# A change to a kernel

A Trainium2 kernel in raw Bass. Each change is traced through the code before it is run; then its result is given, and at the end why.

## The inputs

From the reference program:

~~~python
D_MODEL = 1024
BATCH = 1
SEQ = 512
DEPTH = 2
GRID_W = 64
CTX_LEN = 256
Q_BLOCK = 128
ROPE_BASE = 10000.0
EPS = 1e-6
NEG_INF = -1e30
MLA_HEADS = 8
MLA_Q_RANK = 256
MLA_KV_RANK = 128
MLA_NOPE = 64
MLA_ROPE = 32
MLA_V = 64
SWA_HEADS = 8
SWA_KV_HEADS = 2
SWA_DIM = 64
SWA_WINDOW = 128
NA_HEADS = 8
NA_DIM = 64
NA_KH = 8
NA_KW = 16
GQA_HEADS = 4
GQA_KV_HEADS = 2
GQA_DIM = 128
D_FF = 2816
CONV_W = 3
EVEN_MLA_IN = MLA_Q_RANK + MLA_KV_RANK + MLA_ROPE
EVEN_SWA_IN = (SWA_HEADS + 2 * SWA_KV_HEADS) * SWA_DIM
EVEN_IN = EVEN_MLA_IN + EVEN_SWA_IN
EVEN_MIX = MLA_HEADS * MLA_V + SWA_HEADS * SWA_DIM
ODD_NA_IN = 3 * NA_HEADS * NA_DIM
ODD_GQA_IN = (GQA_HEADS + 2 * GQA_KV_HEADS) * GQA_DIM
ODD_IN = ODD_NA_IN + ODD_GQA_IN
ODD_MIX = NA_HEADS * NA_DIM + GQA_HEADS * GQA_DIM
kernel_name = 'hybrid_mla_swa_natten_gqa_convffn_prefix'
~~~

The reference program's inputs, by name, type and shape:

~~~text
x: float32 [1, 512, 1024]
c: float32 [1, 1024]
ctx: float32 [1, 256, 1024]
c_ctx: float32 [1024]
ada_w: float32 [2, 1024, 6144]
ada_b: float32 [2, 6144]
pre_mix_g: float32 [2, 1024]
post_mix_g: float32 [2, 1024]
pre_ffn_g: float32 [2, 1024]
post_ffn_g: float32 [2, 1024]
ffn_up: float32 [2, 1024, 5632]
ffn_conv_w: float32 [2, 3, 2816]
ffn_conv_b: float32 [2, 2816]
ffn_down: float32 [2, 2816, 1024]
even_w_in: float32 [1, 1024, 1184]
even_w_out: float32 [1, 1024, 1024]
mla_q_norm_g: float32 [1, 256]
mla_w_uq: float32 [1, 256, 768]
mla_kv_norm_g: float32 [1, 128]
mla_w_ukv: float32 [1, 128, 1024]
swa_sink: float32 [1, 8]
odd_w_in: float32 [1, 1024, 2560]
odd_w_out: float32 [1, 1024, 1024]
na_rpb: float32 [1, 8, 15, 31]
gqa_q_g: float32 [1, 128]
gqa_k_g: float32 [1, 128]
~~~

## The kernel

This version passes the check below. Parts that the changes do not touch are left out, as marked.

~~~python
import math
from contextlib import ExitStack
import concourse.bass as bass
import numpy as np
from concourse import mybir
P = 128
D = 1024
LAT, CTX = 512, 256
ROWS = LAT + CTX
LT, NT = LAT // P, ROWS // P
KC = D // P
GRID_W = 64
EPS = 1e-6
NEG = -1e30
Q_RANK, KV_RANK, ROPE_D, NOPE = 256, 128, 32, 64
MLA_IN = Q_RANK + KV_RANK + ROPE_D
MLA_D = NOPE + ROPE_D
EVEN_IN, ODD_IN = 1184, 2560
FF = 2816
FT = FF // P
ADA_COLS = 256
ADA_UNITS = 6 * D // ADA_COLS
# ... lines 23 to 33 left out
def run_loop(eng, first, last, body, chain=None, growth=0):
    if last <= first:
        return
    if last == first + 1:
        body(first)
        return
    with eng.Fori(first, last) as i:
        if chain is not None:
            start = chain.n
            chain.term = (i - first) * growth if growth else 0
        body(i)
        if chain is not None:
            assert chain.n - start == growth, (chain.n - start, growth)
            chain.term, chain.n = 0, start + growth * (last - first)
class Attention:
    def __init__(self, name, heads, d, dv, units, mix_chunk, banded=False, bias=None, sink=False):
# ... lines 50 to 54 left out
        self.full = units == NT
# ... lines 56 to 73 left out
        self.q_rounds = [[0, 1, 2], [3, 4, 5]] if self.full else [[0, 1], [2, 3]]
# ... lines 75 to 78 left out
        self.acols = ROWS if self.full else LAT
        self.prep_at = 1 if self.full else 0
# ... lines 81 to 92 left out
def build(nc, I, C, out):
# ... lines 94 to 105 left out
    with ctx:
# ... lines 107 to 110 left out
        G_EL, Y_EL = FT * ROWS, NT * D
# ... lines 112 to 120 left out
        conv = sb("conv", [P, 2, FT, 4])
# ... lines 122 to 137 left out
        G = arena[:, 0:G_EL].rearrange("p (t r) -> p t r", t=FT)
# ... lines 139 to 178 left out
        mla_in = [plain(MLA_IN) for _ in range(NT)]
# ... lines 180 to 222 left out
        IN_CHUNKS = [[(0, MLA_IN, range(NT)), (MLA_IN, 512, range(NT)), (MLA_IN + 512, 256, range(NT))],
# ... lines 224 to 230 left out
        CONSTS += [(g_mla[:, 0:Q_RANK], I["mla_q_norm_g"].to_broadcast([P, Q_RANK])),
                   (g_mla[:, Q_RANK:], I["mla_kv_norm_g"].to_broadcast([P, KV_RANK])),
                   (g_gqa[:, 0, :], I["gqa_q_g"].to_broadcast([P, P])),
                   (g_gqa[:, 1, :], I["gqa_k_g"].to_broadcast([P, P])),
                   (sinks[:, :], I["swa_sink"].to_broadcast([P, 8]))]
# ... lines 236 to 243 left out
        PHASES = [
            ("ada", dict(t=ADA_FIRST)),
            ("norm0", norm_growth(NT, 0, 1, 2)),
# ... lines 247 to 251 left out
            ("up0", dict(t=ADA_UNITS, mm=2 * FT, w=FT, f=FT)),
            ("down0", dict(mm=FT * N0, w=FT, ev=2 * N0, g=FT)),
# ... lines 254 to 258 left out
            ("up1", dict(mm=2 * FT, w=FT, f=FT)),
            ("down1", dict(mm=2 * FT // 2 * N1, w=FT, ev=2 * N1, g=FT)),
# ... lines 261 to 272 left out
        def ada_round(layer, g):
            if layer == 0:
                return g if g < ADA_FIRST else base("in0", "t") + ADA_IN0[g - ADA_FIRST]
            return base("up0", "t") + g
# ... lines 277 to 286 left out
        NORMS = {
            "norm0": (None, (0, 1), (0, 0), None, ("pre_mix_g", 0), None, None),
# ... lines 289 to 293 left out
        NORM_TILES = {"norm0": NT, "norm1": N0, "norm2": NT, "norm3": N1, "norm4": N1}
        NORM_STREAMS = {"norm0": 2, "norm1": 2, "norm2": 2, "norm3": 1, "norm4": 1}
        def x_source(name, t):
            k = NORMS[name][5]
            if k is None:
                return I["x"][0, t * P:(t + 1) * P, :] if t < LT else I["ctx"][0, (t - LT) * P:(t - LT + 1) * P, :]
# ... lines 300 to 303 left out
        def _(sp):
            def raw_free(u):
                at_least(sp, w_lo_done, u - 1)
            def k_unit(u, w, k0, kn, c0, cn):
                raw_free(u)
                v = w.rearrange("(k p) c -> p k c", p=P)
                dst = w_raw[:, u % 2, 0:kn * cn].rearrange("p (k c) -> p k c", c=cn)
                if kn == 1:
                    for a, b in ((0, cn // 2), (cn // 2, cn)):
                        sp.dma_start(dst[:, 0, a:b], v[:, k0, c0 + a:c0 + b]).then_inc(w_in[u % 2], 16)
                else:
                    for a, b in ((0, kn // 2), (kn // 2, kn)):
                        sp.dma_start(dst[:, a:b, :], v[:, k0 + a:k0 + b, c0:c0 + cn]).then_inc(w_in[u % 2], 16)
            def up_unit(layer, t, slot):
                v = I["ffn_up"][layer].rearrange("(k p) c -> p k c", p=P)
                for half in range(2):
                    dst = w_raw[:, slot, half * 1024:(half + 1) * 1024].rearrange("p (k c) -> p k c", k=KC)
                    sp.dma_start(dst, v[:, :, ds(up_cols(t, half), P)]).then_inc(w_in[slot], 16)
            def down_unit(layer, k, half, slot):
                for j in range(2):
                    src = I["ffn_down"][layer][ds((k + j) * P, P), half * 512:(half + 1) * 512]
                    sp.dma_start(w_raw[:, slot, j * 512:(j + 1) * 512], src).then_inc(w_in[slot], 16)
            def ada_unit(layer, g, slot):
                v = I["ada_w"][layer].rearrange("(k p) c -> p k c", p=P)
                sp.dma_start(ada_raw[:, slot], v[:, :, ds(g * ADA_COLS, ADA_COLS)]).then_inc(ada_in[slot], 16)
                b = I["ada_b"][layer:layer + 1, ds(g * ADA_COLS, ADA_COLS)]
                sp.dma_start(ada_bias[:, slot], b.to_broadcast([2, ADA_COLS])).then_inc(ada_in[slot], 16)
            def mod_loads(name):
                gate, scale, shift = NORMS[name][:3]
                last = {"norm0": 8, "norm1": 24, "norm2": 32, "norm3": 48, "norm4": 48}[name]
                for s in range(2):
                    sp.wait_ge(ada_out[s], 16 * last // 2)
                for m, lc in enumerate((gate, scale, shift)):
                    if lc is None:
                        continue
                    for v in range(NORM_STREAMS[name]):
                        src = mods[lc[0], v:v + 1, lc[1] * D:(lc[1] + 1) * D]
                        sp.dma_start(mod_row[m][v], src.to_broadcast([P, D])).then_inc(mod_in, 16)
            def gain_loads(name):
                post, pre = NORMS[name][3:5]
                for n, g in enumerate((post, pre)):
                    if g is not None:
                        src = I[g[0]][g[1]:g[1] + 1, :]
                        sp.dma_start(h_tok[n], src.to_broadcast([P, D])).then_inc(gain_in, 16)
            def x_moves(name, tiles):
                T, st = NORM_TILES[name], NORMS[name][6]
                for t in tiles:
                    if t < 2 and NORMS[name][5] is not None:
                        for s in range(2):
                            sp.wait_ge(x_st[s], 16 * base(name, "xs") // 2)
                    if t >= 2 and NORMS[name][0] is None:
                        sp.wait_ge(h_scaled, base(name, "h") + t - 1)
                    elif t >= 2:
                        sp.wait_ge(x_added, base(name, "y") + t - 1)
                        q = t - 2
                        dst = out[0, q * P:(q + 1) * P, :] if st == "out" else xs[st][q * P:(q + 1) * P, :]
                        sp.dma_start(dst, x_new[q % 2]).then_inc(x_st[q % 2], 16)
                    if t < T:
                        sp.dma_start(x_in[t % 2], x_source(name, t)).then_inc(x_ld[t % 2], 16)
            def head_loads(name, a, before):
                def rows(src, c, n, tiles=NT):
                    return src[0:tiles * P, ds(c, n)].rearrange("(t p) c -> p t c", p=P)
                def load(h, s):
                    def put(dst, src):
                        sp.dma_start(dst, src).then_inc(head_in[s], 16)
# ... lines 369 to 376 left out
                    elif a.name == "swa":
                        kv = (h // 4) * 64 if isinstance(h, int) else h * 0
                        put(q, rows(proj[0], h * 64 + MLA_IN, 64))
                        put(k, rows(proj[0], kv + MLA_IN + 512, 64))
                        put(v, rows(proj[0], kv + MLA_IN + 640, 64))
# ... lines 382 to 386 left out
                            src = toeplitz[ds(h * 15 + (1 - rl), NA_ROWS),
                                           GRID_W - 1:GRID_W - 1 + GRID_W * (TZ_W - 1)]\
                                .rearrange("r (c x) -> c r x", x=TZ_W - 1)[:, :, 0:GRID_W]
                            dst = na_bias[s][rl * GRID_W:(rl + 1) * GRID_W, :].rearrange("p (r c) -> p r c", c=GRID_W)
                            put(dst, src)
                    else:
                        put(q, rows(proj[1], h * P + 1536, P, LT))
                        kv = (h // 2) * P
                        put(k, rows(proj[1], kv + 2048, P))
                        put(v, rows(proj[1], kv + 2048 + 256, P))
                for h in range(2):
                    if before is not None:
                        pn, pa = before
                        hp = pa.heads - 2 + h
                        sp.wait_ge(t_free, base(pn, "t") + pa.prep_end(hp))
                        sp.wait_ge(v_split, base(pn, "hd") + hp + 1)
                    load(h, h)
                def pair(i):
                    for s in range(2):
                        h = i * 2 + s
                        waits = [(t_free, a.prep_end(h - 2) + base(name, "t")),
                                 (v_split, h + (base(name, "hd") - 1))]
                        if a.bias == "na":
                            waits.append((mx_done, (h - 1) * a.nu + base(name, "s")))
                        wait_apart(sp, *waits)
                        load(h, s)
                if a.name in ("swa", "gqa"):
                    for i in range(1, a.pairs):
                        pair(i)
                else:
                    pair(1)
                    run_loop(sp, 2, a.pairs, pair)
            for g in range(ADA_FIRST):
                if g >= 2:
                    sp.wait_ge(t_free, ada_round(0, g - 2) + 1)
# ... lines 422 to 432 stand in the diff
            units += [(I["even_w_out"][0], 4 * n, 4, c, 512) for c in (0, 512) for n in range(2)]
            for n in range(8):
                for g in range(ADA_FIRST + 2 * n, ADA_FIRST + 2 * n + 2):
                    sp.wait_ge(t_free, ada_round(0, g - 2) + 1)
                    ada_unit(0, g, g % 2)
                k_unit(n + 2, *units[n + 2])
            for u in (10, 11):
                k_unit(u, *units[u])
            for layer in range(2):
                names = [("mla", "swa"), ("na", "gqa")][layer]
                nm, nf = ("norm1", "norm2") if layer == 0 else ("norm3", "norm4")
                if layer == 0:
                    stages_stored(sp, base("mla", "st"))
                    sp.wait_ge(kpe_out, 16 * NT)
                else:
                    stages_stored(sp, base("in1", "st") + LT + 2 * NT)
                    sp.wait_ge(tz_out, 16)
                head_loads(names[0], ATT[layer][0], None)
                if layer == 1:
                    stages_stored(sp, base("na", "st"))
                head_loads(names[1], ATT[layer][1], (names[0], ATT[layer][0]))
                sp.wait_ge(o_lo, OL0 + base(nm, "hd"))
                mod_loads(nm)
                gain_loads(nm)
                x_moves(nm, range(2))
                up, w_up, w_down = f"up{layer}", base(f"up{layer}", "w"), base(f"down{layer}", "w")
                for t in range(2):
                    raw_free(w_up + t)
                    up_unit(layer, t, t)
                x_moves(nm, range(2, ROWT[layer] + 2))
                if layer == 0:
                    sp.wait_ge(x_added, base(nm, "y") + NT)
                    for g in range(2):
                        ada_unit(1, g, g)
                def up_trip(i):
                    for k in range(2):
                        wait_apart(sp, (w_lo_done, i * 2 + (w_up + 2 + k - 1)))
                        up_unit(layer, i * 2 + (k + 2), k)
                        if layer == 0:
                            wait_apart(sp, (t_free, i * 2 + (base(up, "t") + k + 1)))
                            ada_unit(1, i * 2 + (k + 2), k)
                run_loop(sp, 0, FT // 2 - 1, up_trip)
                for half in range(2):
                    w0 = w_down + half * (FT // 2)
                    def down_trip(i):
                        for k in range(2):
                            wait_apart(sp, (w_lo_done, i * 2 + (w0 + k - 1)))
                            down_unit(layer, i * 4 + 2 * k, half, (w0 + k) % 2)
                    down_trip(0)
                    if layer == half == 0:
# ... lines 483 to 489 stand in the diff
                mod_loads(nf)
                if layer == 0:
                    w_in1 = base("in1", "w")
                    units = [(I["odd_w_in"][0], 4 * n, 4, c, cn) for c, cn, _ in IN_CHUNKS[1] for n in range(2)]
                    units += [(I["odd_w_out"][0], 4 * n, 4, c, 512) for c in (0, 512) for n in range(2)]
                    for n in range(2):
                        k_unit(w_in1 + n, *units[n])
                sp.wait_ge(g_lo, base(f"down{layer}", "g") + FT)
                gain_loads(nf)
                x_moves(nf, range(2))
                if layer == 0:
                    k_unit(w_in1 + 2, *units[2])
                x_moves(nf, range(2, NORM_TILES[nf] + 2))
                if layer == 0:
                    for n in range(3, len(units)):
                        k_unit(w_in1 + n, *units[n])
        @block.tensor
        def _(pe):
            mm = nc.tensor.matmul
            def three(out_, s_hi, s_lo, m_hi, m_lo, start=True, stop=True):
                mm(out_, s_hi, m_hi, start=start, stop=False)
                mm(out_, s_hi, m_lo, start=False, stop=False)
                return mm(out_, s_lo, m_hi, start=False, stop=stop)
            def ring_free(r):
                at_least(pe, t_free, r - 1)
            def ada_mm(use, r, slot, inc=None):
                ring_free(r)
                pe.wait_ge(ada_in[slot], use * 32)
                o = bank(6 + slot, ADA_COLS)[0:2, :]
                for k in range(KC):
                    last = mm(o, silu[:, k, :], ada_raw[:, slot, k, :], start=k == 0, stop=k == KC - 1)
                last.then_inc(t_done, 1)
            def ada_across(r, slot, count):
                ring_free(r)
                pe.wait_ge(ada_summed, count)
# ... lines 525 to 580 left out
            def in_projection(layer):
# ... lines 582 to 585 left out
                for ci, (c0, cn, tiles) in enumerate(IN_CHUNKS[layer]):
                    for n in range(2):
# ... lines 588 to 598 left out
                        if layer == 0:
                            for v in range(0 if u == 1 else u, u + 1):
                                for k in range(2):
                                    g = ADA_FIRST + 2 * v + k
                                    ada_mm(g // 2 + 1, ada_round(0, g), k)
# ... lines 604 to 607 left out
                if layer == 0:
                    pe.wait_ge(t_free, t0 + 14)
                    for kn, k0, n in ((2, 0, 384), (1, 2, 512)):
# ... lines 611 to 624 left out
                        for k in range(2):
                            g = ADA_FIRST + 2 * u + k
                            ada_mm(g // 2 + 1, ada_round(0, g), k)
                        u += 1
            def attention(name, a):
# ... lines 630 to 656 left out
                def pv(h, s, j):
                    chunks = [c for rnd in a.units[j][3] for c in rnd]
                    t = a.units[j][0]
                    b = 4 if a.full else 4 + s
# ... lines 661 to 665 left out
                def step(i, s, j, last_pair, first=False):
                    h = i * 2 + s
                    last_head = last_pair and s == 1
                    unit = h * a.nu + (S0 + j)
                    j2, s2, h2 = j + 2, s, h
                    if j2 >= a.nu:
                        j2, s2, h2 = j2 - a.nu, 1 - s, h + 1
                    if not (last_head and s2 != s):
                        if j2 == 0:
                            pe.wait_ge(t_free, a.prep_end(h2) + T0)
                        pe.wait_ge(exp_done, unit + 1)
                        scores(h2, s2, j2)
                    pe.wait_ge(p_scaled, unit + 1)
                    probs_t(h, j, last_head)
                    if not first:
                        pj, p_s, ph = (j - 1, s, h) if j else (a.nu - 1, 1 - s, h - 1)
                        pv_of(ph, p_s, pj, last_head and j > 0)
                    n = 2 * (j - a.prep_at)
                    if n in (0, 2) and not last_head:
                        if n == 0:
                            wait_head(i, s)
                        prep(h + 1, 1 - s, (n, n + 1))
# ... lines 688 to 693 left out
                def pv_of(h, s, j, last_head):
                    pe.wait_ge(t_free, a.unit_round(h, j, last_head) + (T0 + a.unit_rounds[j]))
                    if j == 0:
                        pe.wait_ge(v_split, h + (H0 + 1))
                        pe.wait_ge(o_lo, h + (H0 + OL0 - (0 if a.full else 1)))
# ... lines 699 to 707 left out
                step(0, 0, 0, False, first=True)
                def body(i):
                    for s in range(2):
                        for j in range(a.nu):
                            if s or j:
                                step(i, s, j, False)
                    step(i + 1, 0, 0, False)
                run_loop(pe, 0, a.pairs - 1, body)
                i = a.pairs - 1
                for s in range(2):
                    for j in range(a.nu):
                        if s or j:
                            step(i, s, j, True)
# ... lines 721 to 734 left out
            def feed_up(layer):
                name = f"up{layer}"
                F0, U0, full = base(name, "f"), base(name, "w"), layer == 0
                pe.wait_ge(t_free, base(name, "t"))
                pe.wait_ge(acc_evac, base(name, "ev"))
                def product(half, slot):
                    b = 3 * slot
                    wh = w_hi[:, slot, half * 1024:(half + 1) * 1024].rearrange("p (k c) -> p k c", k=KC)
                    wl = w_lo[:, slot, half * 1024:(half + 1) * 1024].rearrange("p (k c) -> p k c", k=KC)
                    regions = [(bank(b + 2 * half), slice(0, LAT))]
                    if full:
                        regions.append((bank(b + 1, CTX, CTX * half), slice(LAT, ROWS)))
                    for k in range(KC):
                        for wt, m, st, sp_ in ((wh, act_hi, k == 0, False), (wh, act_lo, False, False),
                                               (wl, act_hi, False, k == KC - 1)):
                            for o, rows in regions:
                                last = mm(o, wt[:, k, :], m[:, k, rows], start=st, stop=sp_)
                    last.then_inc(mm_done, 1)
                def tile(i, k, free):
                    pe.wait_ge(w_lo_done, i * 2 + (U0 + k + 1))
                    if free:
                        pe.wait_ge(gated, i * 2 + (F0 + k - 1))
                    product(0, k)
                    product(1, k)
                    if full:
                        ada_across(i * 2 + (base(name, "t") + k), k, i * 2 + (k + 1))
                for k in range(2):
                    tile(0, k, False)
                run_loop(pe, 1, FT // 2, lambda i: [tile(i, k, True) for k in range(2)])
            def feed_down(layer):
                name = f"down{layer}"
                U0, G0, ev = base(name, "w"), base(name, "g"), base(name, "ev")
                tiles = range(ROWT[layer])
                pe.wait_ge(gated, base(name, "f"))
                H = FT // 2
                for half in range(2):
                    def unit(i, k, start=False, stop=False):
                        n = half * H + 1 + k
                        pe.wait_ge(w_lo_done, i * 2 + (U0 + n + 1))
                        pe.wait_ge(g_lo, i * 2 + (G0 + n + 1))
# ... lines 775 to 783 stand in the diff
                    unit((H - 3) // 2, 1, stop=True)
                    for b in tiles:
                        last_use[b] = ev + b + 1
                    ev += len(tiles)
            pe.wait_ge(sc_ready, 1)
            mm(bank(0, 2)[0:2, :], silu[:, 0, :], silu[:, 0, :], start=True, stop=True).then_inc(pv_done, 1)
            for g in range(ADA_FIRST):
                ada_mm(g // 2 + 1, g, g % 2)
            pe.wait_ge(const_in, CONST_IN)
            norm_turns("norm0", lambda t: first_tile(0, t))
            in_projection(0)
            attention("mla", MLA)
            attention("swa", SWA)
            out_projection(0)
            norm_turns("norm1")
            feed_up(0)
            feed_down(0)
            norm_turns("norm2", lambda t: first_tile(1, t))
            in_projection(1)
            attention("na", NA)
            attention("gqa", GQA)
            out_projection(1)
            norm_turns("norm3")
            feed_up(1)
            feed_down(1)
        @block.scalar
        def _(act):
            A = nc.scalar.activation
            own = Chain(act, act_self)
            for dst, src in CVEC:
                act.dma_start(dst, src, allow_slow_non_contiguous=True).then_inc(c_in, 16)
            act.wait_ge(c_in, 16)
            A(cexp[:, :, :], cvec[:, :, :], ACT.Exp, scale=-1.0).then_inc(act_self, 1)
            own.n += 1
            for dst, src in CONSTS:
# ... lines 819 to 860 left out
            def projection_splits(units, u0, mm0, tiles_of, between=None):
                done = mm0
                for n, size in enumerate(units):
# ... lines 864 to 866 left out
                    if size is None:
# ... lines 868 to 870 left out
                    split_hi(u0 + n + 2, (u0 + n) % 2, size)
# ... lines 872 to 879 left out
            def attention(name, a):
# ... lines 881 to 898 left out
                def exps(h, j, unit):
                    t, lo, n, _ = a.units[j]
                    p, sb0 = j % 2, (j % 2) * 2
                    wait_apart(act, (mx_done, unit + 1))
# ... lines 903 to 914 left out
                def outputs(h, i, s):
                    b = 4 if a.full else 4 + s
# ... lines 917 to 921 left out
                def step(i, s, j, last_pair):
                    h = i * 2 + s
                    last_head = last_pair and s == 1
                    unit = h * a.nu + (S0 + j)
                    at_least(act, pv_done, unit + (PV0 - 1))
                    probs_hi(h, j, last_head)
                    j2, h2 = (j + 2, h) if j + 2 < a.nu else (j + 2 - a.nu, h + 1)
                    if not (last_head and j + 2 >= a.nu):
                        exps(h2, j2, unit + 2)
                    if j == 0 and not (isinstance(h, int) and h == 0):
                        outputs(h - 1, i - 1 if s == 0 else i, 1 - s)
                    n = 2 * (j - a.prep_at)
                    if n in (0, 2) and not last_head:
                        prep(h + 1, 2 + (1 - s), 1 - s, (n, n + 1))
# ... lines 936 to 940 left out
                step(0, 0, 0, False)
                def body(i):
                    for s in range(2):
                        for j in range(a.nu):
                            if s or j:
                                step(i, s, j, False)
                    step(i + 1, 0, 0, False)
                run_loop(act, 0, a.pairs - 1, body)
                i = a.pairs - 1
                for s in range(2):
                    for j in range(a.nu):
                        if s or j:
                            step(i, s, j, True)
# ... lines 954 to 963 left out
            def late_split(name, n, T, size):
                act.wait_ge(mm_done, base(name, "mm") + (n + 1) * T)
                w_loaded(base(name, "w") + n + 2)
                split_hi(None, n % 2, size)
            def feed_up(layer):
# ... lines 969 to 972 left out
                def tile(i, k, size, free):
                    wait_apart(act, (mm_done, i * 4 + (M0 + 2 * k + (2 if layer == 0 else 1))),
                               *([(gated, i * 2 + (F0 + k - 1))] if free else []))
                    c = conv_acc[:, k, 0:cols]
                    prm = conv[:, layer, ds(i * 2 + k, 1), :]
                    A(c, ps[:, 3 * k * 512:3 * k * 512 + cols], ACT.Identity,
                      scale=prm[:, 0, 1:2], bias=prm[:, 0, 3:4]).then_inc(centre, 1)
                    act.wait_ge(taps, i * 2 + (F0 + k + 1))
                    A(c, c, ACT.Gelu_apprx_tanh).then_inc(gelu, 1)
                    act.wait_ge(mm_done, i * 4 + (M0 + 2 * k + 2))
                    act.wait_ge(w_in[k], i * 32 + (32 * (U0 // 2) + 64))
                    split_hi(None, k, size)
                for k in range(2):
                    tile(0, k, 2048, False)
                run_loop(act, 1, FT // 2 - 1, lambda i: [tile(i, k, 2048, True) for k in range(2)])
                for k in range(2):
                    tile(FT // 2 - 1, k, 1024, True)
            def feed_down(layer, after):
# ... lines 991 to 993 left out
                H = FT // 2
# ... lines 995 to 1000 left out
                def step(i, k, half, c, w=1024, g=True):
                    n = c + k
                    done = (mm_done, i * (2 * T) + (M0 + (n + 1) * T))
                    if w:
                        wait_apart(act, done, (w_in[n % 2], i * 32 + 32 * ((U0 + n + 2) // 2 + 1)))
                        split_hi(None, n % 2, w)
                    else:
                        wait_apart(act, done)
                    if g:
                        m = n + 2 - (H if n + 2 >= H and half is None else 0)
                        g_split(i * 4 + 2 * ((n + 2) % H if half is None else n + 2 - half * H), n % 2)
                run_loop(act, 0, 4, lambda i: [step(i, k, 0, 0) for k in range(2)])
                step(0, 0, 0, 8)
                step(0, 0, None, 9)
# ... lines 1015 to 1017 left out
                step(0, 0, None, 10)
                run_loop(act, 0, 4, lambda i: [step(i, k, 1, 11) for k in range(2)])
                step(0, 0, 1, 19)
                if after:
                    late_split(name, FT - 2, T, after)
            for u in range(2):
                w_loaded(u)
                split_hi(u, u, 4 * MLA_IN)
            norm("norm0")
# ... lines 1027 to 1034 left out
            norm("norm2", lambda: late_split("down0", FT - 1, NT, 2048))
# ... lines 1036 to 1045 left out
        def _(dve):
            V = nc.vector
            own = Chain(dve, dve_self)
            def minus_hi(out_, full, hi, sem_):
                V.tensor_sub(out_, full, hi.bitcast(fp32)).then_inc(sem_, 1)
# ... lines 1051 to 1053 left out
            def ada_evac(r, slot, use):
                dve.wait_ge(t_done, r + 1)
                at_least(dve, ada_out[slot], (use - 1) * 16)
                V.tensor_add(ada_row[:, slot, :], bank(6 + slot, ADA_COLS)[0:2, :], ada_bias[:, slot, :])\
                    .then_inc(t_free, 1)
# ... lines 1059 to 1070 left out
            def ada_multiply(slot, use):
                dve.wait_ge(ada_in[slot], use * 32)
                for k in range(KC):
                    for v in range(2):
                        w, x = ada_raw[:, slot, k, :], silu[:, k, v:v + 1]
                        if k:
                            last = k == KC - 1 and v == 1
                            dve.wait_ge(dve_self, own.term + (own.n - (0 if last else 1)))
                            ins = V.scalar_tensor_tensor(out=ada_sum[:, v, :], in0=w, scalar=x,
                                                         in1=ada_sum[:, v, :], op0=ALU.mult, op1=ALU.add)
                        else:
                            ins = V.tensor_scalar(ada_sum[:, v, :], w, x, None, ALU.mult)
                        if k == KC - 1 and v == 1:
                            ins.then_inc(ada_summed, 1)
                        else:
                            own.inc(ins)
# ... lines 1087 to 1201 left out
            def in_projection(layer):
# ... lines 1203 to 1209 left out
                if layer == 0:
                    todo = [
                        dict(n=MLA_IN, norms=[(0, Q_RANK), (Q_RANK, KV_RANK)],
# ... lines 1213 to 1227 left out
                def splits_and_ada():
                    split_lo(W0 + n + 2, n % 2, sizes[n])
                    if layer == 0:
                        for k in range(2):
                            g = ADA_FIRST + 2 * n + k
                            ada_evac(ada_round(0, g), k, g // 2 + 1)
# ... lines 1234 to 1253 left out
            def attention(name, a):
# ... lines 1255 to 1274 left out
                def maxima(h, s, j, unit):
                    t, lo, n, _ = a.units[j]
                    p, sb0 = j % 2, (j % 2) * 2
                    wait_apart(dve, (s_done, unit + 1),
# ... lines 1279 to 1300 left out
                def sums(j, unit):
                    n, p = a.units[j][2], j % 2
                    dve.wait_ge(exp_done, unit + 1)
# ... lines 1304 to 1313 left out
                def outputs(h, i, s):
                    b = 4 if a.full else 4 + s
# ... lines 1316 to 1321 left out
                def step(i, s, j, last_pair):
                    h = i * 2 + s
                    last_head = last_pair and s == 1
                    unit = h * a.nu + (S0 + j)
                    j2, s2, h2 = (j + 2, s, h) if j + 2 < a.nu else (j + 2 - a.nu, 1 - s, h + 1)
                    ahead = not (last_head and j + 2 >= a.nu)
                    if ahead:
                        maxima(h2, s2, j2, unit + 2)
                    if not (last_head and j + 1 >= a.nu):
                        sums((j + 1) % a.nu, unit + 1)
                    probs_lo(h, j, last_head)
                    if j == 0 and not (isinstance(h, int) and h == 0):
                        outputs(h - 1, i - 1 if s == 0 else i, 1 - s)
                    n = 2 * (j - a.prep_at)
                    if n in (0, 2) and not last_head:
                        prep(h + 1, 2 + (1 - s), 1 - s, (n, n + 1))
                prep(0, 0, 0, range(4))
                for j in range(2):
                    maxima(0, 0, j, S0 + j)
                    if j == 0:
                        sums(j, S0 + j)
                if name == "na":
                    stages_stored(dve, base(name, "st"))
                step(0, 0, 0, False)
                grow = 0
                for u in a.units:
                    biased_unit = bool(a.bias and u[2])
                    grow += 1 + (1 if a.sink else 0) + (1 if biased_unit else 0) + (1 if a.sink else 0)
                def body(i):
                    for s in range(2):
                        for j in range(a.nu):
                            if s or j:
                                step(i, s, j, False)
                    step(i + 1, 0, 0, False)
                run_loop(dve, 0, a.pairs - 1, body, own, 2 * grow)
                i = a.pairs - 1
                for s in range(2):
                    for j in range(a.nu):
                        if s or j:
                            step(i, s, j, True)
                outputs(a.heads - 1, i, 1)
            def out_projection(layer):
                for n in range(3):
                    split_lo(base(f"out{layer}", "w") + n + 2, n % 2, 2048)
                    if n == 0:
                        modulation(("norm1", "norm3")[layer])
            def feed_up(layer):
                name = f"up{layer}"
                M0, U0, F0, T0 = (base(name, k) for k in ("mm", "w", "f", "t"))
                full = layer == 0
                cols = ROWS if full else LAT
                for s in range(2):
# ... lines 1374 to 1380 stand in the diff
                    dve.wait_ge(centre, i * 2 + (F0 + k + 1))
                    for a, b in segments:
                        own.inc(V.scalar_tensor_tensor(out=c[:, a + 1:b], in0=g[:, a:b - 1], scalar=prm[:, 0, 0:1],
                                                       in1=c[:, a + 1:b], op0=ALU.mult, op1=ALU.add))
                    own.wait()
                    for a, b in segments:
                        last = V.scalar_tensor_tensor(out=c[:, a:b - 1], in0=g[:, a + 1:b], scalar=prm[:, 0, 2:3],
                                                      in1=c[:, a:b - 1], op0=ALU.mult, op1=ALU.add)
                    last.then_inc(taps, 1)
                    dve.wait_ge(gelu, i * 2 + (F0 + k + 1))
                    dve.wait_ge(mm_done, i * 4 + (M0 + 2 * k + 2))
                    dst = G[:, ds(i * 2 + k, 1), :].rearrange("p o r -> p (o r)")
                    if full:
# ... lines 1394 to 1406 stand in the diff
                U0, G0 = base(name, "w"), base(name, "g")
                H = FT // 2
                def g_split(n, chunk_, s):
                    dve.wait_ge(g_hi, n + (G0 + 1))
                    minus_hi(act_lo[:, 2 * s:2 * s + 2, 0:cols], G[:, ds(chunk_, 2), 0:cols],
                             act_hi[:, 2 * s:2 * s + 2, 0:cols], g_lo)
                for n in range(2):
                    g_split(n, 2 * n, n)
                def step(i, k, c, half, w=1024, g=True):
                    n = c + k
                    if w:
                        split_lo(i * 2 + (U0 + n + 2), n % 2, w)
# ... lines 1419 to 1428 stand in the diff
                if layer == 0:
                    ada_evac(ada_round(1, FT + 1), 1, ADA_UNITS)
                run_loop(dve, 0, 4, lambda i: [step(i, k, 11, 1) for k in range(2)])
                step(0, 0, 19, 1)
                if after:
                    split_lo(U0 + FT, 0, after)
                modulation(("norm2", "norm4")[layer])
            own.inc(V.memset(stream[:, :, :], 0.0))
            own.wait()
            for v in range(2):
                own.inc(V.memset(stream[:, v, v:v + 1], 1.0))
            own.wait()
            V.memset(mhalf[:, :], -0.5).then_inc(o_lo, 1)
            dve.wait_ge(c_in, 16)
            dve.wait_ge(act_self, 1)
            own.inc(V.tensor_scalar_add(cexp[:, :, :], cexp[:, :, :], 1.0))
            own.wait()
            own.inc(V.reciprocal(cexp[:, :, :], cexp[:, :, :]))
            own.wait()
            V.tensor_mul(silu[:, :, :], cvec[:, :, :], cexp[:, :, :]).then_inc(sc_ready, 1)
            for g in range(ADA_FIRST):
                ada_evac(g, g % 2, g // 2 + 1)
            for u in range(2):
                split_lo(u, u, 4 * MLA_IN)
            dve.wait_ge(const_in, CONST_IN)
            own.inc(V.tensor_scalar(sinks8[:, :], sinks[:, :], 1.0 / SWA.scale, None, ALU.mult))
            modulation("norm0")
            norm("norm0")
            in_projection(0)
            attention("mla", MLA)
            attention("swa", SWA)
            out_projection(0)
            norm("norm1", lambda: split_lo(base("up0", "w") + 1, 1, 2048))
            feed_up(0)
            feed_down(0, 2048)
# ... lines 1464 to 1473 left out
        def _(pool):
# ... lines 1475 to 1508 left out
            def in_projection(layer):
                name = f"in{layer}"
                done, q, nsq = [base_staged[layer]], [base(name, "st")], [base(name, "nsq")]
                def stores(tiles, n, norm_widths, dst, latent=False):
# ... lines 1513 to 1522 left out
                    def store(t):
                        done[0] += 1
                        pool.wait_ge(staged, done[0])
                        if latent:
                            pool.dma_start(proj[0][t * P:(t + 1) * P, Q_RANK + KV_RANK:MLA_IN],
                                           mla_in[t][:, Q_RANK + KV_RANK:MLA_IN]).then_inc(kpe_out, 16)
# ... lines 1529 to 1542 left out
                def ada(n):
                    if layer == 0:
                        for k in range(2):
                            g = ADA_FIRST + 2 * n + k
                            ada_store(0, ada_round(0, g), k, g)
                n = 0
                widths = [[(Q_RANK, 1), (KV_RANK, 1)], [], []] if layer == 0 else [[], [], [], [(P, 4)], [(P, 2)]]
                for (c, cn, tiles), nw in zip(IN_CHUNKS[layer], widths):
                    ada(n)
                    stores(tiles, cn, nw, (proj[layer], c), latent=layer == 0 and n == 0)
                    ada(n + 1)
                    n += 2
                if layer == 0:
                    for dst, cols in ((mla_q, 384), (mla_kv, 512)):
                        for half in range(2):
                            stores(range(NT), cols, [], (dst, half * cols))
                        ada(n)
                        n += 1
            def attention(name, a):
# ... lines 1562 to 1573 left out
                def scale(j, unit):
                    n, p = a.units[j][2], j % 2
                    wait_apart(pool, (rc_done, unit + 1))
# ... lines 1577 to 1580 left out
                def step(i, s, j, last_pair):
                    h = i * 2 + s
                    last_head = last_pair and s == 1
                    unit = h * a.nu + (S0 + j)
                    if not (last_head and j + 2 >= a.nu):
                        scale((j + 2) % a.nu, unit + 2)
                    if j == a.prep_at and not last_head:
                        fills = head_fills[name][1 - s]
                        values(h + 1, 1 - s, i * a.load_inc + (fills + (1 if s == 0 else 2) * a.load_inc),
                               h * a.nu + (S0 + PV0))
# ... lines 1591 to 1593 left out
                step(0, 0, 0, False)
                def body(i):
                    for s in range(2):
                        for j in range(a.nu):
                            if s or j:
                                step(i, s, j, False)
                    step(i + 1, 0, 0, False)
                run_loop(pool, 0, a.pairs - 1, body, own, 2)
                i = a.pairs - 1
                for s in range(2):
                    for j in range(a.nu):
                        if s or j:
                            step(i, s, j, True)
# ... lines 1607 to 1609 left out
            norm("norm0")
            own.inc(Q.memset(rpb[:, :], 0.0))
            own.wait()
            pool.dma_start(rpb[:, 48:48 + 31], I["na_rpb"][0].rearrange("h r c -> (h r) c")).then_inc(tz_in, 16)
# ... lines 1614 to 1625 left out
            run_loop(pool, 0, FT // 2, lambda i: [ada_store(1, i * 2 + (T0 + 2 + k), k, i * 2 + (2 + k))
# ... lines 1627 to 1633 left out
            for s in range(2):
                pool.wait_ge(x_st[s], 16 * total["xs"] // 2)
                pool.wait_ge(ada_out[s], 16 * ADA_UNITS)
_INS = ["x", "ctx", "ada_w", "ada_b", "pre_mix_g", "post_mix_g", "pre_ffn_g", "post_ffn_g",
        "ffn_up", "ffn_down", "even_w_in", "even_w_out", "mla_q_norm_g",
# ... lines 1639 to 1660 left out
def kernel(**inputs):
# ... lines 1662 to 1664 left out
    arrays, I, C = {}, {}, {}
    packed = shape_constants()
    packed["streams"] = np.stack([inputs["c"][0], inputs["c_ctx"]]).reshape(2, KC, P).transpose(2, 1, 0)
    packed["conv"] = np.concatenate([inputs["ffn_conv_w"], inputs["ffn_conv_b"][:, None]], axis=1)\
        .reshape(2, 4, FT, P).transpose(3, 0, 2, 1)
    for group, named in ((I, {n: inputs[n] for n in _INS}), (C, packed)):
# ... lines 1671 to 1676 left out
    build(nc, I, C, out)
    r = _run(nc, [arrays], core_ids=[0])
    return r.results[0]["out_0"]
~~~

## The check

Each version is built for the chip and then run in the instruction-level simulator with its race detector on. The run must end, and the outputs must be finite and agree with the reference within bounds. A version can fail by a data race, a semaphore race, a deadlock, NaN or inf, wrong values, a read of memory that it has not written, or a refusal by the build. The simulator fills memory that was never written with NaN and refuses most reads of bytes that still belong to an earlier tile.

## Change 1, to the kernel above

~~~diff
--- before.py
+++ after.py
@@ -422,11 +422,10 @@
                 ada_unit(0, g, g % 2)
                 if g == 2:
                     x_moves("norm0", range(2))
-                if g in (3, 5):
-                    n = g // 2 - 1
-                    k_unit(n, I["even_w_in"][0], 4 * n, 4, 0, MLA_IN)
+            gain_loads("norm0")
+            for n in range(2):
+                k_unit(n, I["even_w_in"][0], 4 * n, 4, 0, MLA_IN)
             mod_loads("norm0")
-            gain_loads("norm0")
             x_moves("norm0", range(2, NT))
             units = [(I["even_w_in"][0], 4 * n, 4, c, cn) for c, cn, _ in IN_CHUNKS[0] for n in range(2)]
             units += [(I["mla_w_uq"][0], 0, 2, 0, 8 * MLA_D), (I["mla_w_ukv"][0], 0, 1, 0, 16 * NOPE)]
@@ -483,7 +482,9 @@
                         for k in range(2):
                             sp.wait_ge(t_free, ada_round(1, FT - 2 + k) + 1)
                             ada_unit(1, FT + k, k)
-                    run_loop(sp, 1, FT // 4, down_trip)
+                            run_loop(sp, 1 + 2 * k, 3 + 2 * k, down_trip)
+                    else:
+                        run_loop(sp, 1, FT // 4, down_trip)
                     sp.wait_ge(w_lo_done, w0 + FT // 2 - 1 - 1)
                     down_unit(layer, 4 * (FT // 4), half, (w0 + FT // 2 - 1) % 2)
                 sp.wait_ge(g_lo, base(f"down{layer}", "g") + 16)
@@ -775,9 +776,10 @@
                         s = n % 2
                         unit_mm(s, tiles, 2, 512, (act_hi, act_lo), 2 * s, start, stop)
                     unit(0, -1, start=True)
+                    run_loop(pe, 0, 2, lambda i: [unit(i, k) for k in range(2)])
                     if layer == half == 0:
                         ada_across(ada_round(1, FT), 0, FT + 1)
-                    run_loop(pe, 0, (H - 3) // 2, lambda i: [unit(i, k) for k in range(2)])
+                    run_loop(pe, 2, (H - 3) // 2, lambda i: [unit(i, k) for k in range(2)])
                     unit((H - 3) // 2, 0)
                     if layer == half == 0:
                         ada_across(ada_round(1, FT + 1), 1, FT + 2)
@@ -1374,7 +1376,7 @@
                     dve.wait_ge(x_st[s], 16 * base(name, "xs") // 2)
                 if full:
                     ada_multiply(0, ADA_UNITS // 2 + 1)
-                def tile(i, k, size):
+                def tile(i, k, size, ada=full):
                     prm = conv[:, layer, ds(i * 2 + k, 1), :]
                     c, g = conv_acc[:, k, :], ps[:, 3 * k * 512:3 * k * 512 + cols]
                     segments = [(0, LAT)] + ([(LAT, ROWS)] if full else [])
@@ -1394,13 +1396,13 @@
                         V.tensor_mul(dst[:, LAT:ROWS], c[:, LAT:ROWS], bank(3 * k + 1, CTX, CTX))
                     V.tensor_mul(dst[:, 0:LAT], c[:, 0:LAT], bank(3 * k + 2)).then_inc(gated, 1)
                     split_lo(i * 2 + (U0 + k + 2), k, size)
-                    if full:
+                    if ada:
                         ada_evac(i * 2 + (T0 + k), k, i + (ADA_UNITS // 2 + 1))
                         ada_multiply(1 - k, i + (ADA_UNITS // 2 + 1 + k))
                 run_loop(dve, 0, FT // 2 - 1, lambda i: [tile(i, k, 2048) for k in range(2)], own,
                          2 * (2 + 2 * KC - 1) if full else 2)
                 for k in range(2):
-                    tile(FT // 2 - 1, k, 1024)
+                    tile(FT // 2 - 1, k, 1024, full and k == 0)
             def feed_down(layer, after):
                 name = f"down{layer}"
                 cols = ROWS if layer == 0 else LAT
@@ -1419,10 +1421,12 @@
                     if g:
                         g_split(i * 2 + (n + 2), i * 4 + 2 * ((n + 2) % H if half is None else n + 2 - half * H),
                                 n % 2)
-                run_loop(dve, 0, 4, lambda i: [step(i, k, 0, 0) for k in range(2)])
-                if layer == 0:
-                    ada_evac(ada_round(1, FT), 0, ADA_UNITS)
-                    ada_multiply(1, ADA_UNITS)
+                for i in (0, 2):
+                    run_loop(dve, i, i + 2, lambda i: [step(i, k, 0, 0) for k in range(2)])
+                    if layer == 0:
+                        g = FT + i // 2
+                        ada_evac(ada_round(1, g - 1), (g - 1) % 2, (g - 1) // 2 + ADA_UNITS // 2 + 1)
+                        ada_multiply(g % 2, g // 2 + ADA_UNITS // 2 + 1)
                 step(0, 0, 8, 0)
                 step(0, 0, 9, None)
                 step(0, 0, 10, None)
~~~

### Trace

**Step 1, the hunks.**
- SP start: both `k_unit` calls leave the `ada_unit` loop for after it, and `gain_loads("norm0")` moves ahead of them and of `mod_loads`. Touches `w_raw`, `w_in`, `h_tok[1]`, `gain_in`.
- SP down projection, layer 0, half 0: the `down_trip` loop 1..4 splits into 1..2 after `ada_unit(1, 22, 0)` and 3..4 after `ada_unit(1, 23, 1)`. Touches `ada_raw`, `ada_bias`, `ada_in`, `w_raw`.
- PE `feed_down`: the unit loop splits 0..1 and 2..3 for every layer and half; `ada_across` for g=22 moves between them. Touches banks 6/7, `t_done`, `ada_summed`.
- DVE `tile` gains `ada=full`; the last tile of `feed_up` passes false.
- DVE `feed_down`: loop 0..3 splits by twos, followed in layer 0 by the evacuation of g=21 with the multiply of g=22, then 22 with 23.

**Step 2, SP start.** `mod_loads` uses `"norm0": 8`, so the first loop covers g=0..7 and the old conditions 3 and 5 gave n=0 and 1. The new loop issues the same two units. `raw_free(u)` asks for `w_lo_done` at u-1, which is -1 or 0: nothing to wait for.
Could the later load starve a g? SP waits `t_free >= ada_round(0, g-2)+1`, at most 6 for g=7. PE runs `ada_mm` for all eight g, and DVE all eight `ada_evac`, before DVE's `split_lo(u, u, ...)`. ACT asks for `w_loaded(u)` after its setup. No printed ada instruction needs `w_raw`, so there is no circle.

**Step 3, the early gain load.** `NORMS["norm0"]` has post None and pre `("pre_mix_g", 0)`, so one DMA writes `h_tok[1]` and raises `gain_in` by 16. Formerly it followed `mod_loads`' wait on `ada_out[s] >= 64`. Does `h_tok[1]` share bytes with something the ada phase still uses? The allocation lines are left out. The likeliest partner would be `ada_raw`. Yet SP later issues `ada_unit(0, 8, 0)` after `x_moves("norm0", range(2, NT))`, whose last wait is `h_scaled` at t-1 = 4, while norm0 has 6 tiles. The passing code therefore fills `ada_raw` while norm0 may still be working, which argues for separate space. `w_hi` and `w_lo` of units 0 and 1 are likewise live through norm0. The count in `gain_in` is unchanged and it has its own semaphore, separate from `mod_in`. An alias with setup-only scratch cannot be excluded from the printed lines; a small doubt remains.

**Step 4, index arithmetic on DVE.** `ADA_UNITS` = 6·1024/256 = 24, FT = 22, H = 11; write T for `base("up0","t")`. `feed_up` multiplies g=0 first. `tile(0,0)` evacuates g=0 and multiplies g=1; a middle `tile(5,1)` evacuates 11 and multiplies 12 in slot 0 at use 5+13+1 = 19. `tile(10,0)` evacuates 20 and multiplies 21. `tile(10,1)` now does neither.
In `feed_down`, i=0: g=22, `ada_evac(T+21, 1, 10+12+1=23)`, `ada_multiply(0, 11+13=24)`. i=2: g=23, `ada_evac(T+22, 0, 24)`, `ada_multiply(1, 24)`. The retained evacuation of FT+1 takes g=23, slot 1, use 24. Each g from 0 to 23 is multiplied once and evacuated once, and slots and uses follow g%2 and g//2+13.

**Step 5, the own chain.** Does the missing ada work upset `growth`? The `run_loop` over 0..9 uses the default `ada=full`: per tile 2 `own.inc` for the segments plus 2·KC-1 = 15, twice, as declared. The last two tiles and the new multiplies are straight code with `own.term` 0, and `own.n` advances as they are emitted. The down loops take no chain, and the printed `g_split` uses `g_lo`; `split_lo` is left out, but it was already inside a chainless loop. The lambda's own `i` hides the outer `i`, and `step`'s `g` is a parameter.

**Step 6, reuse of `ada_sum`, `ada_row` and banks 6/7.** Multiply 22 overwrites `ada_sum` that PE read for round 21; `ada_evac` first waits `t_done >= T+22`, raised by that product. Multiply 23 stands behind the same wait for round 22. `ada_evac(T+21, 1, 23)` asks `ada_out[1] >= 352`, the store of g=19. Accumulation steps wait on `dve_self`, so no same-engine read runs ahead; the Trainium skill's VectorE page says the automatic DRAIN does not make a same-engine read-after-write safe, and names a semaphore as one cure.
PE's round 22 goes to bank 6 after `ring_free`, `t_free >= T+21`, the evacuation of g=20; round 23 in bank 7 needs T+22, the evacuation of g=21. The output units are banks in `tiles = range(6)`, so an open accumulation in 0..5 is not touched: the PSUM page says `first_mm` clears only its own bank.

**Step 7, is there a circle between PE and DVE?** PE's last `feed_up` tile waits `ada_summed >= 22`, met by multiply 21 in `tile(10,0)`. DVE's evacuation of 20 there needs round 20, issued by PE in its own `tile(10,0)`.
In `feed_down`, PE does unit 0, then i=0: units 1, 2; i=1: 3, 4; then waits `ada_summed >= 23`. That comes after DVE steps 0..3. DVE step 3 splits unit 5 after ACT's split, which waits unit 3's `mm_done`; its `g_split` waits `g_hi` for n=5. Unit 4 itself needs `w_lo_done` for unit 4 and `g_lo` at G0+5, both from step 2. So PE is past unit 3 before it blocks, and DVE reaches the multiply.
PE then runs i=2,3: units 5..8, then unit 9, then waits for 24. DVE steps 4..7 need PE up to unit 7 and provide up to unit 9; then evacuation 22 needs round 22, already issued. Step 8 supplies unit 10, which PE runs after round 23. The final evacuation finds `t_done`. No circle.

**Step 8, SP in the down phase.** Trip 0 loads units 0, 1. At k=0 the wait is `t_free >= T+21`, from `tile(10,0)`; g=22 loads. Trips 1 and 2 load units 2..5, the last waiting `w_lo_done` through unit 3, from DVE step 1. Then k=1 waits `t_free >= T+22`, which DVE now raises only after step 3. Does step 3 need a weight still held back? Its highest unit is 5, already issued. Then g=23 loads and trips 3, 4 bring units 6..9; the trailing unit 10 is unchanged. Had the loop not been split here, this wait would also precede unit 2 and hang; the split removes that.
`ada_raw` slot 1 and its bias were last read by multiply 21 and evacuation 21, both before `t_free` T+22. `ada_in` waits of 24·32 match 24 fills per slot. For half 1 and layer 1 the `else` keeps 1..4; the `k` inside `down_trip` is local.

**Step 9, stores and later users.** Pool's visible loop stores g=2..23 in round order, and g=21 merely appears later. `mod_loads("norm2")` asks for 32 units, meaning g up to 7 of layer 1. Other loops only split at a trip boundary, with absolute `i`, so half 1's units 11..21 keep their waits.

**Step 10, weighing.** No fault was found. The riskiest new access is SP's `ada_unit(1, 23, 1)` behind the delayed evacuation, closed by the trips 1..2 placed before it and the wait on `ada_round(1, FT - 2 + k) + 1`. The residual doubt is the unseen placement of `h_tok[1]`. The forecast is that the version passes.

Verdict before the run: it passes the check (chance of passing: 92 in 100).

### Result

The version passed the check.

## Why change 1 passed

A near version deadlocked:

~~~text
DeadlockException: Deadlock detected!
simulate(): machine quiescent with 6 timeline(s) still parked — deadlock:
  Core 0: SP waits for DVE, DVE waits for ACT, ACT waits for SP.
  The program has branches, so an instruction said to be still to come may never run.
  Core 0: SP is stuck at I-466 (DMACopy, kernel.py:328): t_free (Sem117) is 299 and must be >= 300. DVE I-12452 (TensorTensor, kernel.py:1057) would add 1, but comes 12 instructions after I-12417, where DVE is stuck; 118 more instructions would add to it.
[cut]
~~~

From that version to this one:

~~~diff
--- before.py
+++ after.py
@@ -483,5 +483,7 @@
                             sp.wait_ge(t_free, ada_round(1, FT - 2 + k) + 1)
                             ada_unit(1, FT + k, k)
-                    run_loop(sp, 1, FT // 4, down_trip)
+                            run_loop(sp, 1 + 2 * k, 3 + 2 * k, down_trip)
+                    else:
+                        run_loop(sp, 1, FT // 4, down_trip)
                     sp.wait_ge(w_lo_done, w0 + FT // 2 - 1 - 1)
                     down_unit(layer, 4 * (FT // 4), half, (w0 + FT // 2 - 1) % 2)
~~~

The easiest place to break is SP's wait `sp.wait_ge(t_free, ada_round(1, FT - 2 + k) + 1)` at k=1. With T for `base("up0", "t")` it needs T+22. DVE now evacuates g=21 only after down steps 0 to 3. Those steps split weight units 2 to 5, and ACT's high split of each first waits on `w_in`, which SP's DMAs raise.

`run_loop(sp, 1 + 2 * k, 3 + 2 * k, down_trip)` issues trips 1 and 2, units 2 to 5, before that wait, so DVE can reach the evacuation.

The near version kept `run_loop(sp, 1, FT // 4, down_trip)` after both waits, leaving only units 0 and 1 loaded. Its message shows the circle: SP at `t_free` 299 needing 300, "SP waits for DVE, DVE waits for ACT, ACT waits for SP". If 300 is T+22, T is 278 and 299 means g=20 was evacuated; the missing increment is a TensorTensor, which fits `V.tensor_add` in `ada_evac`. DVE is likely parked at the split of unit 2; the message does not name that wait. The deciding rule, that an in-order queue must issue what its own wait depends on, follows from the code and the message.

On a chip. No chip run of this version is shown, and a pass in the simulator leaves that open.

The trace in hindsight. The forecast was right. Step 8 decided it: it found that the T+22 wait placed ahead of unit 2 would hang, which is the near version's deadlock, and that trips 1 and 2 (units 2 to 5) cover DVE's need through step 3. Step 7 closed the PE side: units 1 to 4 precede the wait for `ada_summed` 23, while DVE step 3 needs PE only through unit 3. Step 3 rested on left-out allocation lines: it argued that `h_tok[1]` is apart from `ada_raw` and left an overlap with setup scratch open; the pass shows no harmful overlap in the simulator. Step 5 could not see `split_lo`, and step 9 sees only part of Pool's store code.

To carry over. When an engine's buffer-release increment is moved later behind other work, list what that work consumes and check that the queue waiting on the release has already issued all of it, here weight units 2 to 5 before the `t_free` wait.
